# A change to a kernel

A Trainium2 kernel in raw Bass. Each change is traced through the code before it is run; then its result is given, and at the end why.

## The inputs

From the reference program:

~~~python
D_MODEL = 1024
BATCH = 1
SEQ = 128
DEPTH = 2
DEC_BATCH = 1
DEC_SEQ = 512
PAST_LEN = 128
GRID_W = 64
ATT_HEADS = 8
ATT_QK_DIM = 64
ATT_V_DIM = 2 * ATT_QK_DIM
ATT_QK_WIDTH = ATT_HEADS * 2 * ATT_QK_DIM
ATT_WIDTH = ATT_HEADS * ATT_V_DIM
ROPE_BASE = 10000.0
ROPE_AXIS_DIM = ATT_QK_DIM // 2
Q_BLOCK = 128
CONV_WIDTH = D_MODEL
CONV_K = 3
REC_HEADS = 8
REC_DK = 128
REC_DV = D_MODEL // REC_HEADS
REC_KW = REC_HEADS * REC_DK
REC_WIDTH = REC_HEADS * REC_DV
REC_CHUNK = 32
N_BRANCH = 3
PEER_HEADS = 8
PEER_N_KEYS = 128
PEER_N_EXPERTS = PEER_N_KEYS * PEER_N_KEYS
PEER_KEY_DIM = 256
PEER_HALF = PEER_KEY_DIM // 2
PEER_TOPK = 16
PEER_BLOCK = 128
LN_EPS = 1e-5
DEEPNORM_ALPHA = (2 * DEPTH) ** 0.25
DEEPNORM_BETA = (8 * DEPTH) ** -0.25
IN_SIZES = (ATT_QK_WIDTH, ATT_QK_WIDTH, ATT_WIDTH,
            CONV_WIDTH, CONV_WIDTH, CONV_WIDTH,
            REC_KW, REC_KW, REC_KW, REC_WIDTH, REC_WIDTH,
            N_BRANCH * D_MODEL)
W_IN_COLS = sum(IN_SIZES)
~~~

The reference program's inputs, by name, type and shape:

~~~text
x_prompt: float32 [1, 128, 1024]
x_sample: float32 [1, 512, 1024]
c: float32 [1, 1024]
cache_attn_k: float32 [1, 2, 128, 8, 128]
cache_attn_v: float32 [1, 2, 128, 8, 128]
state_hgrn: float32 [1, 2, 2, 8, 128, 128]
c_ctx: float32 [1024]
mod_w: float32 [2, 1024, 6144]
mod_b: float32 [2, 6144]
w_in: float32 [2, 1024, 14336]
attn_lambda: float32 [2, 4, 64]
attn_subln: float32 [2, 128]
conv_w: float32 [2, 3, 1024]
conv_b: float32 [2, 1024]
rec_lb: float32 [2, 2, 1024]
rec_norm: float32 [2, 128]
w_branch: float32 [2, 3, 1024, 1024]
w_out: float32 [2, 1024, 1024]
ln_g: float32 [2, 2, 1024]
ln_b: float32 [2, 2, 1024]
peer_wq: float32 [2, 1024, 2048]
peer_keys: float32 [2, 8, 2, 128, 128]
peer_u: float32 [2, 16384, 1024]
peer_v: float32 [2, 16384, 1024]
~~~

## The kernel

This version passes the check below. Parts that the changes do not touch are left out, as marked.

~~~python
import itertools
import math
from contextlib import ExitStack, contextmanager
import numpy as np
import concourse.bass as bass
from concourse import mybir
F32 = mybir.dt.float32
F32R = mybir.dt.float32r
U32 = mybir.dt.uint32
ALU = mybir.AluOpType
ACT = mybir.ActivationFunctionType
AX = mybir.AxisListType
P = 128
D = 1024
KT = D // P
DEPTH = 2
LAT = 512
CTX = 128
TOK = LAT + CTX
NB = TOK // P
CHUNK = 512
HALF = CHUNK // 2
HEADS = 8
QK = 64
# ... lines 25 to 27 left out
PH = 8
TOPK = 16
# ... lines 30 to 38 left out
def fresh(name):
    return f"{name}_{next(COUNT)}"
# ... lines 41 to 50 left out
def stage(nc, *names):
    with ExitStack() as ctx:
        sems = [ctx.enter_context(nc.semaphore(fresh(n))) for n in names]
# ... lines 54 to 56 left out
        with nc.Block(no_gpsimd_drain=True) as block:
            yield block, sems
# ... lines 59 to 61 left out
    def __init__(self, weights, act_split, channel_major, engine, evac, after_on=None, after=None, after_all=False):
        self.weights, self.act_split, self.channel_major = weights, act_split, channel_major
        self.engine, self.evac, self.after_on, self.after, self.after_all = engine, evac, after_on, after, after_all
        self.tiles = HALF // P if channel_major else NB
class Turn:
    def __init__(self, rows, out_split, column, ident):
        self.rows, self.out_split, self.column, self.ident = rows, out_split, column, ident
        self.tiles = NB
# ... lines 70 to 95 left out
def projections(nc, name, jobs, ring, beside=None, then=None):
    beside = beside or Beside()
    weighted = [job for job in jobs if isinstance(job, Job)]
    runs = [(job, e) for job in jobs for e in ((0, 1) if isinstance(job, Job) else (None,))]
# ... lines 100 to 103 left out
    tiles = [(r, m) for r, (job, e) in enumerate(runs) for m in range(job.tiles)]
# ... lines 105 to 107 left out
    with ExitStack() as ctx:
# ... lines 109 to 111 left out
        with stage(nc, f"{name}_w0", f"{name}_w1", f"{name}_tile", f"{name}_free0", f"{name}_free1",
# ... lines 113 to 127 left out
            def pieces(i):
# ... lines 129 to 146 left out
            def _(pe):
                for t, (r, m) in enumerate(tiles):
# ... lines 149 to 171 left out
                    for at, toks in spans:
                        for k in range(KT):
# ... lines 174 to 177 left out
                            for n, (w, x) in enumerate(((wh, xh), (wh, xl), (wl, xh))):
                                w_ap, x_ap = w[:, k, w_cols], x[:, k, toks]
                                lhs, rhs = (w_ap, x_ap) if job.channel_major else (x_ap, w_ap)
                                cols = TOK // 2 if job.channel_major else HALF
# ... lines 182 to 196 left out
            def _(act):
                def split(i):
                    for p, (k0, k1) in enumerate(pieces(i)):
# ... lines 200 to 206 left out
                for r, (job, e) in enumerate(runs):
                    if isinstance(job, Turn):
                        for t, b in tiles_of(r):
                            act.wait_ge(tile_done, t + 1)
                            act.activation(job.out_split[0][:, :, b * P:(b + 1) * P], eight(psum[t % 4]), ACT.Copy,
                                           scale=job.column).then_inc(turn_high, 1)
# ... lines 213 to 222 left out
            def _(dve):
                def split(i):
                    for p, (k0, k1) in enumerate(pieces(i)):
# ... lines 226 to 231 left out
                for r, (job, e) in enumerate(runs):
                    if isinstance(job, Turn):
                        for t, b in tiles_of(r):
                            at = slice(b * P, (b + 1) * P)
                            dve.wait_ge(turn_high, turns_to[r] + b + 1)
                            nc.vector.scalar_tensor_tensor(job.out_split[1][:, :, at], eight(psum[t % 4]), job.column,
                                                           job.out_split[0][:, :, at].bitcast(F32), ALU.mult, ALU.subtract).then_inc(slot_free[t % 4], 1)
# ... lines 239 to 251 left out
            def _(pool):
                beside.prepare(pool)
                step = Steps(pool, pool_steps)
                for t, (r, m) in enumerate(tiles):
# ... lines 256 to 262 left out
MOD_GROUPS = 4
FIRST_CHUNKS = 2 * D // CHUNK
# ... lines 265 to 268 left out
def mod_store(eng, T, l, i, pieces, stored, n=1):
    rows = T["mod_rows"][l, :, CHUNK * i:CHUNK * (i + n)].rearrange("a q (i g n) -> g (a q) i n", g=MOD_GROUPS, n=P)
    for g in range(MOD_GROUPS):
        eng.dma_start(rows[g], pieces[32 * g:32 * g + 2]).then_inc(stored, 16)
def mod_row(T, l, cond, part):
    return T["mod_rows"][bass.ds(l, 1), cond, part * D:(part + 1) * D].to_broadcast([P, D])
def mod_multiply(nc, out, csilu, weights):
    for k in range(KT):
        for g in range(MOD_GROUPS):
            last = nc.tensor.matmul(out[32 * g:32 * (g + 1), :], csilu[:, k, :], weights[:, k, g * P:(g + 1) * P], start=k == 0, stop=k == KT - 1)
    return last
def begin(nc, T, h_split, ident, ring, main, room):
    high, low = h_split
    with ExitStack() as ctx:
        def sb(name, shape, dt=F32):
            return ctx.enter_context(nc.sbuf_tensor(fresh(name), shape, dt))
        lb_in, rows = sb("lb_in", [2, DEPTH, D]), sb("lb_out", [2, DEPTH, 2, D])
        top, total, sel = sb("lb_top", [2, 1, D]), sb("lb_total", [2, D]), sb("lb_sel", [2, DEPTH])
        cond, csilu = sb("mod_cond", [P, KT, 2]), sb("mod_csilu", [P, KT, 32])
        pieces = sb("mod_pieces", [P, FIRST_CHUNKS, P])
        more = sb("mod_w", [P, KT, CHUNK])
# ... lines 290 to 293 left out
        ps_mod = ctx.enter_context(nc.psum_tensor(fresh("mod_ps"), [P, FIRST_CHUNKS * P], F32))
        psum = [ctx.enter_context(nc.psum_tensor(fresh(f"mt_ps{i}"), [P, D], F32)) for i in range(2)]
        with stage(nc, *[f"be_w{i}" for i in range(FIRST_CHUNKS)], "be_cond", "be_lb", "be_x", "be_copied", "be_bias", "be_vec", "be_zero", "be_silu",
                   "be_tile", "be_sum", "be_rows", "be_exp", "be_dve", "be_lbrows", "be_lbout", "be_mod", "be_tp", "be_high", "be_low", "be_first") as (block, sems):
            w_loaded = sems[0:FIRST_CHUNKS]
            (cond_in, lb_loaded, x_in, copied, bias_in, vec_in, zeroed, silu_done, tile_done, summed, rows_out, exped, dve_steps,
             lb_ready, lb_out, modulated, transposed, high_done, low_done, first_in) = sems[FIRST_CHUNKS:]
            @block.sync
            def _(sp):
                sp.dma_start(cond[:], T["cond"]).then_inc(cond_in, 16)
                sp.dma_start(bufs[0], mod_weights(T, slice(0, 1), 0)).then_inc(w_loaded[0], 16)
                sp.dma_start(lb_in[:], T["rec_lb"].rearrange("j d n -> d j n")).then_inc(lb_loaded, 16)
                sp.dma_start(sel[:], T["sel"][0:2, :]).then_inc(lb_loaded, 16)
                for i in range(1, FIRST_CHUNKS):
                    sp.dma_start(bufs[i], mod_weights(T, slice(0, 1), i)).then_inc(w_loaded[i], 16)
                sp.dma_start(pieces[:], mod_bias(T, slice(0, 1), 0, FIRST_CHUNKS)).then_inc(bias_in, 16)
                sp.dma_start(ident[:], T["ident"]).then_inc(copied, 16)
# ... lines 311 to 314 left out
                sp.dma_start(T["mod_silu"], csilu[:]).then_inc(rows_out, 16)
                sp.wait_ge(summed, 1)
                mod_store(sp, T, slice(0, 1), 0, pieces, rows_out, FIRST_CHUNKS)
# ... lines 318 to 323 left out
                sp.dma_start(T["lb_rows"].rearrange("d l a n -> d (l a n)"), rows[:].rearrange("p l a n -> p (l a n)")).then_inc(lb_out, 16)
# ... lines 325 to 330 left out
            def _(pool):
                nc.gpsimd.memset(csilu[:], 0.0).then_inc(zeroed, 1)
            @block.scalar
            def _(act):
                act.wait_ge(zeroed, 1)
                act.wait_ge(cond_in, 16)
                act.activation(csilu[:, :, 0:2], cond[:], ACT.Silu).then_inc(silu_done, 1)
                act.wait_ge(dve_steps, 2)
                act.activation(lb_in[:], lb_in[:], ACT.Exp).then_inc(exped, 1)
# ... lines 340 to 344 left out
            def _(pe):
                pe.wait_ge(silu_done, 1)
                for i in range(FIRST_CHUNKS):
                    pe.wait_ge(w_loaded[i], 16)
                    mod_multiply(nc, ps_mod[:, i * P:(i + 1) * P], csilu, bufs[i]).then_inc(tile_done, 1)
                pe.wait_ge(copied, 16)
                for b in range(NB):
# ... lines 352 to 354 left out
                    for k in range(KT):
                        last = nc.tensor.transpose(psum[b % 2][:, k * P:(k + 1) * P], xb[b][:, k * P:(k + 1) * P], ident[:])
                    last.then_inc(transposed, 1)
            @block.vector
            def _(dve):
# ... lines 360 to 364 left out
                dve.wait_ge(exped, 1)
# ... lines 366 to 368 left out
                for j in range(DEPTH):
                    step(V.tensor_scalar(rows[:, j, 0, :], total[:], sel[:, j:j + 1], None, ALU.mult))
                    last = V.tensor_scalar(rows[:, j, 1, :], rows[:, j, 0, :], -1.0, 1.0, ALU.mult, ALU.add)
# ... lines 372 to 374 left out
                flat_pieces = pieces[:].rearrange("p i n -> p (i n)")
                V.tensor_tensor(flat_pieces, ps_mod[:], flat_pieces, ALU.add).then_inc(summed, 1)
# ... lines 377 to 379 left out
                for b in range(NB + 1):
# ... lines 381 to 384 left out
                    if b > 0:
                        dve.wait_ge(high_done, b)
                        cols = slice((b - 1) * P, b * P)
                        low_part(nc, low[:, :, cols], psum[(b - 1) % 2][:].rearrange("p (k t) -> p k t", k=KT), high[:, :, cols]).then_inc(low_done, 1)
def merge_jobs(nc, l, T, branch, h_split, branch_split, sig, merged_t, merged_split=None):
# ... lines 390 to 394 left out
    def product(c):
        def evac(eng, ps, m, step):
# ... lines 397 to 400 left out
            if merged_split is None:
# ... lines 402 to 410 left out
def half_cols(c, half):
    return slice(c * CHUNK + half * HALF, c * CHUNK + (half + 1) * HALF)
def w_in(T, l, c):
    return T["w_in"][bass.ds(l, 1), c].rearrange("a p k n -> (a p) k n")
class ConvBeside(Beside):
# ... lines 416 to 420 left out
    def prepare(self, pool):
        for p0, p1 in ((0, 1), (LAT + 1, LAT + 3), (TOK + 3, TOK + 4)):
# ... lines 423 to 426 left out
def conv_branch(nc, l, T, h_split, u, y, merged_t, ring):
    with ExitStack() as ctx:
        cw = ctx.enter_context(nc.sbuf_tensor(fresh("conv_w_sb"), [P, KT, 4], F32))
        out_split = [ctx.enter_context(nc.sbuf_tensor(fresh(f"conv_out_{part}"), [P, KT, TOK], F32R)) for part in ("high", "low")]
        beside = ConvBeside(nc, cw, T["conv"][bass.ds(l, 1)].rearrange("a p k n -> (a p) k n"), u)
        parts = [(0, 0, TOK // 2, 1), (512, TOK // 2, LAT, 1 + TOK // 2), (512 + LAT - TOK // 2, LAT, TOK, LAT + 3)]
        def keep_c(c):
            def evac(eng, ps, m, step):
                return nc.scalar.activation(token_pair(y[:, 4 * c + m, 0:TOK]), bank_pair(ps), ACT.Copy)
            return evac
        def times_c(c):
            def evac(eng, ps, m, step):
# ... lines 439 to 441 left out
                for at, t0, t1, p0 in parts:
                    last = nc.vector.tensor_tensor(u[:, t, p0:p0 + t1 - t0], ps[:, at:at + t1 - t0], y[:, t, t0:t1], ALU.mult)
# ... lines 444 to 449 left out
        def times_b(c):
            def evac(eng, ps, m, step):
                t = 4 * c + m
                for at, t0, t1, p0 in parts:
                    last = nc.vector.tensor_tensor(y[:, t, p0:p0 + t1 - t0], ps[:, at:at + t1 - t0], y[:, t, p0:p0 + t1 - t0], ALU.mult)
                step(last)
                pads = ((0, LAT, 1), (LAT, TOK, LAT + 3))
# ... lines 457 to 463 left out
        gates, products = merge_jobs(nc, l, T, 1, h_split, out_split, u[:, :, 0:TOK], merged_t)
# ... lines 465 to 468 left out
class RotationBeside(Beside):
    names = ("tables", "lam", "cache", "lamsum")
    def __init__(self, nc, ctx, T, l, o_tok, room):
        def sb(name, shape):
            return ctx.enter_context(nc.sbuf_tensor(fresh(name), shape, F32))
        self.nc, self.T, self.one = nc, T, bass.ds(l, 1)
        self.cos, self.sin, self.turned = o_tok[:, 0, 0:LAT], o_tok[:, 0, LAT:2 * LAT], o_tok[:, 1, 0:LAT]
        self.k_new, self.v_old, self.old = room[:, 0:D], room[:, D:2 * D], room[:, 2 * D:3 * D]
        self.kc = self.old.rearrange("p (h j) -> p h j", h=HEADS)
        self.lam_in, self.lam_pr, self.lam = sb("att_lam_in", [P, 4, QK]), sb("att_lam_pr", [P, 2, QK]), sb("att_lam", [P, 4])
        self.neg_lam, self.lam0 = sb("att_neg_lam", [P, 1]), sb("att_lam0", [P, DEPTH])
    def load(self, sp):
# ... lines 481 to 484 left out
        sp.dma_start(self.lam_in[:], T["lam"][self.one].rearrange("a x d -> a (x d)").to_broadcast([P, 4 * QK]).rearrange("p (x d) -> p x d", x=4)).then_inc(lam, 16)
    def finish(self, sp):
        sp.wait_ge(self.low_done, self.split_of(5))
        sp.dma_start(self.kc, self.T["kc"][self.one].rearrange("a p h j -> (a p) h j")).then_inc(self.S[2], 16)
        sp.dma_start(self.v_old, self.T["vc"][self.one].rearrange("a p n -> (a p) n")).then_inc(self.S[2], 16)
        sp.wait_ge(self.S[2], 32)
    def vector_first(self, dve, step):
        dve.wait_ge(self.S[1], 32)
        step(self.nc.vector.tensor_tensor(self.lam_pr[:], self.lam_in[:, 0:4:2, :], self.lam_in[:, 1:4:2, :], ALU.mult))
        self.nc.vector.tensor_reduce(self.lam[:, 0:2], self.lam_pr[:], AX.X, ALU.add).then_inc(self.S[3], 1)
    def scalar_after_half(self, act, i):
        if i == 0:
            act.wait_ge(self.S[3], 1)
            act.activation(self.lam[:, 2:4], self.lam[:, 0:2], ACT.Exp)
    def rotate(self, step, x, first):
        V = self.nc.vector
        if first:
            step.eng.wait_ge(self.S[0], 32)
        step(V.stream_shuffle(self.turned, x, HALF_TURN))
        V.tensor_tensor(self.turned, self.turned, self.sin, ALU.mult)
        step.mark(V.tensor_tensor(x, x, self.cos, ALU.mult))
        step.eng.wait_ge(step.sem, step.base + step.n)
        step(V.tensor_tensor(x, x, self.turned, ALU.add))
def attention(nc, l, T, h_split, o_tok, v_tok, ring, ident):
    with ExitStack() as ctx:
        def sb(name, shape):
            return ctx.enter_context(nc.sbuf_tensor(fresh(name), shape, F32))
        q_t, k_t = sb("att_q", [P, HEADS, TOK]), sb("att_k", [P, HEADS, TOK])
        beside = RotationBeside(nc, ctx, T, l, o_tok, ring[1][:].rearrange("p k n -> p (k n)"))
        def channel(dst, c, scale):
            def evac(eng, ps, m, step):
                return nc.scalar.activation(token_pair(dst[:, 4 * c + m, :]), bank_pair(ps), ACT.Copy, scale=scale)
            return evac
        def rotate(dst, c):
            def after(step, m, half):
                beside.rotate(step, dst[:, 4 * c + half * (HALF // P) + m, 0:LAT], c == 0 and half == 0 and m == 0)
            return after
        def token(dst, c):
            def evac(eng, ps, m, step, half):
                return nc.vector.tensor_copy(dst[:, m, half_cols(c, half)], ps[:, 0:HALF])
            return evac
        projections(nc, "qkv",
                    [Job(w_in(T, l, ZQ + c), h_split, True, "scalar", channel(q_t, c, -SCALE), "vector", rotate(q_t, c)) for c in range(2)]
                    + [Job(w_in(T, l, ZK + c), h_split, True, "scalar", channel(k_t, c, 1.0), "vector", rotate(k_t, c)) for c in range(2)]
                    + [Job(w_in(T, l, ZV + c), h_split, False, "vector", token(v_tok, c)) for c in range(2)], ring, beside)
        attention_core(nc, l, T, q_t, k_t, v_tok, o_tok, ring, ident, beside)
def attention_core(nc, l, T, q_t, k_t, v_tok, o_tok, ring, ident, beside):
    BLOCKS, KEYS = NB, LAT + CTX
    UNITS = HEADS * BLOCKS
    with ExitStack() as ctx:
# ... lines 535 to 543 stand in the diff
        ps_o = ctx.enter_context(nc.psum_tensor(fresh("att_ps_o"), [P, 512], F32))
        PIECES = MOD_CHUNKS if l + 1 < DEPTH else MOD_CHUNKS - FIRST_CHUNKS
        csilu, pieces = sb("att_csilu", [P, KT, 32]), [sb(f"att_piece{j}", [P, P]) for j in range(2)]
        MOD_UNITS = (2, BLOCKS - 1)
        def where(n):
            return n // BLOCKS, n % BLOCKS
        def piece_at(n):
            h, u = where(n)
            i = len(MOD_UNITS) * h + MOD_UNITS.index(u) if u in MOD_UNITS else PIECES
            return i if i < PIECES else None
        def piece_place(i):
# ... lines 555 to 563 stand in the diff
            (scored, biased, exped, mixed, transposed,
             pt_ready, pv_done, o_out, dve_steps, kn_done, k_out, silu_in, mod_in, bias_in, mod_done, mod_summed, *mod_stored) = sems
            @block.sync
            def _(sp):
                one = bass.ds(l, 1)
                sp.dma_start(csilu[:], T["mod_silu"]).then_inc(silu_in, 16)
                def store_piece(i):
                    sp.wait_ge(mod_summed, i + 1)
                    mod_store(sp, T, *piece_place(i), pieces[i % 2][:].unsqueeze(1), mod_stored[i % 2])
                for i in range(PIECES):
                    if i:
                        sp.wait_ge(mod_done, i)
                    sp.dma_start(ring[0][:], mod_weights(T, *piece_place(i))).then_inc(mod_in, 16)
                    if i:
                        store_piece(i - 1)
                    if i >= 2:
                        sp.wait_ge(mod_stored[i % 2], 16 * MOD_GROUPS * (i // 2))
                    sp.dma_start(pieces[i % 2][:].unsqueeze(1), mod_bias(T, *piece_place(i))).then_inc(bias_in, 16)
                sp.wait_ge(mod_done, PIECES)
                sp.dma_start(ring[0][:], w_in(T, l, ZG)).then_inc(k_out, 16)
                store_piece(PIECES - 1)
                sp.dma_start(T["new_v"][one].rearrange("a p n -> (a p) n"), v_tok[:, NB - 1, :]).then_inc(k_out, 16)
                sp.wait_ge(kn_done, HEADS)
                sp.dma_start(T["new_k"][one].rearrange("a p n -> (a p) n"), k_new).then_inc(k_out, 16)
                sp.wait_ge(k_out, 48)
                for j in range(2):
                    sp.wait_ge(mod_stored[j], 16 * MOD_GROUPS * (PIECES // 2))
            @block.tensor
            def _(pe):
                def modulate(n):
                    i = piece_at(n)
                    if i == 0:
                        pe.wait_ge(silu_in, 16)
                    pe.wait_ge(mod_in, 16 * (i + 1))
                    if i:
                        pe.wait_ge(mod_summed, i)
# ... lines 600 to 620 stand in the diff
                    pe.wait_ge(pt_ready, n + 1)
                    if n:
                        pe.wait_ge(o_out, n)
                    if u == 0:
                        nc.tensor.transpose(ps_o[:, P:2 * P], k_t[:, h, LAT:TOK], ident[:])
                    blocks = [0, 1, 2, 3, NB] if u < BLOCKS - 1 else [NB - 1]
                    for b, vb in enumerate(blocks):
                        rows = v_old[:, h * P:(h + 1) * P] if vb == NB else v_tok[:, vb, h * P:(h + 1) * P]
                        last = nc.tensor.matmul(ps_o[:, 0:P], prob_t[n % 2][:, b * P:(b + 1) * P], rows,
# ... lines 630 to 652 stand in the diff
                    act.wait_ge(transposed, n + 1)
                    if n >= 2:
# ... lines 655 to 677 stand in the diff
                def store(n):
                    h, u = where(n)
# ... lines 680 to 686 stand in the diff
                    V.tensor_tensor(pieces[i % 2][:], ps_mod[:, 0:P], pieces[i % 2][:], ALU.add).then_inc(mod_summed, 1)
# ... lines 688 to 703 stand in the diff
        def sb(n, shape):
            return ctx.enter_context(nc.sbuf_tensor(fresh(f"{name}_{n}"), shape, F32))
        self.nc, self.o_tok, self.scratch, self.weight, self.factor = nc, o_tok, scratch, weight, factor
        self.column, self.fac = sb("column", [P, 1]), sb("fac", [P, 1])
        self.ms, self.rstd = sb("ms", [P, NB * HEADS]), sb("rstd", [P, NB * HEADS])
    @property
    def ready(self):
        return self.S[3]
    def load(self, sp):
        sp.dma_start(self.column[:], self.weight).then_inc(self.S[0], 16)
        if self.factor is not None:
            sp.dma_start(self.fac[:], self.factor).then_inc(self.S[0], 16)
    def vector_first(self, dve, step):
        V, ms_done, root_done = self.nc.vector, self.S[1], self.S[2]
        for b in range(NB):
            step(V.tensor_tensor(self.scratch, self.o_tok[:, b, :], self.o_tok[:, b, :], ALU.mult))
            step(V.tensor_reduce(self.ms[:, b * HEADS:(b + 1) * HEADS], self.scratch.rearrange("p (h v) -> p h v", h=HEADS), AX.X, ALU.add))
        V.tensor_scalar(self.ms[:], self.ms[:], 1.0 / P, EPS, ALU.mult, ALU.add).then_inc(ms_done, 1)
        dve.wait_ge(self.S[0], 16 if self.factor is None else 32)
        if self.factor is not None:
            step(V.tensor_scalar(self.column[:], self.column[:], self.fac[:], None, ALU.mult))
        dve.wait_ge(root_done, 1)
        step(V.reciprocal(self.rstd[:], self.rstd[:]))
        self.normalise(step)
    def normalise(self, step):
        pass
    def scalar_after_half(self, act, i):
        if i == 0:
            act.wait_ge(self.S[1], 1)
            act.activation(self.rstd[:], self.ms[:], ACT.Sqrt).then_inc(self.S[2], 1)
class AttentionBeside(NormBeside):
    def normalise(self, step):
        for b in range(NB):
            o = self.o_tok[:, b, :].rearrange("p (h v) -> p h v", h=HEADS)
            self.nc.vector.tensor_tensor(o, o, self.rstd[:, b * HEADS:(b + 1) * HEADS].unsqueeze(2).to_broadcast([P, HEADS, P]),
                                         ALU.mult).then_inc(self.ready, 1)
class ScanHead:
    def __init__(self, ctx, nc, d):
        def sb(name, shape, dt=F32):
            return ctx.enter_context(nc.sbuf_tensor(fresh(f"scan{d}_{name}"), shape, dt))
        self.levels, self.suffix = sb("levels", [P, (LEVELS + 1) * P], F32R), sb("suffix", [P, P], F32R)
# ... lines 745 to 747 left out
class BoundsBeside(Beside):
    names = ("bounds", "consts", "clamped", "logs", "loghigh", "rest")
    def __init__(self, nc, T, d, lb, rows, kk, block, head, halves):
        self.nc, self.T, self.d, self.lb, self.rows, self.kk, self.head = nc, T, d, lb, rows, kk, head
        self.first, self.n_halves = kk[:, block, 0:D // 2], halves
        self.spare = [kk[:, b, D // 2:D] for b in (0, 1, 2)]
    def load(self, sp):
        T, d, head = self.T, self.d, self.head
        for j in range(2):
            sp.dma_start(self.lb[:, j, :], self.rows(j)).then_inc(self.S[0], 16)
# ... lines 758 to 788 left out
def recurrent_branch(nc, l, T, h_split, q_t, o_tok, kk, ring, ident):
    with ExitStack() as ctx:
        i_tok = ctx.enter_context(nc.sbuf_tensor(fresh("rec_i"), [P, NB, D], F32))
        def channel(c):
            def evac(eng, ps, m, step):
                return nc.scalar.activation(token_pair(q_t[:, 4 * c + m, :]), bank_pair(ps), ACT.Silu)
# ... lines 795 to 799 left out
        for d, first in enumerate((RFF, RFB)):
            with ExitStack() as bounds:
                head = ScanHead(bounds, nc, d)
                loop = bounds.enter_context(ExitStack())
                lb = loop.enter_context(nc.sbuf_tensor(fresh(f"rec_bounds{d}"), [P, 2, D], F32))
# ... lines 805 to 808 left out
                def refine(c):
                    def after(step, m, half):
                        at = half_cols(c, half)
                        step(nc.gpsimd.tensor_tensor(kk[:, m, at], kk[:, m, at], lb[:, 1, at], ALU.mult))
                        step.mark(nc.gpsimd.tensor_tensor(kk[:, m, at], kk[:, m, at], lb[:, 0, at], ALU.add))
# ... lines 814 to 824 left out
                scan(nc, l, T, d, q_t, i_tok, kk, o_tok, ring, ident, w_in(T, l, (RFB, RG)[d]), head)
def recurrent_out(nc, l, T, h_split, o_tok, sig, merged_t, ring, ident):
    with ExitStack() as ctx:
        branch_split = [ctx.enter_context(nc.sbuf_tensor(fresh(f"rec_out_{part}"), [P, KT, TOK], F32R)) for part in ("high", "low")]
        gate = merged_t[:].rearrange("p k t -> p (k t)").rearrange("p (b n) -> p b n", b=NB)
        beside = NormBeside(nc, ctx, "recm", o_tok, sig.rearrange("p k t -> p (k t)")[:, 0:D],
# ... lines 831 to 835 left out
        def times_gate(c):
            def after(step, m, half):
                for j in range(2):
                    h = 4 * c + 2 * half + j
                    at = slice(h * P, (h + 1) * P)
                    last = nc.vector.scalar_tensor_tensor(o_tok[:, m, at], o_tok[:, m, at], beside.rstd[:, m * HEADS + h:m * HEADS + h + 1],
                                                          gate[:, m, at], ALU.mult, ALU.mult)
# ... lines 843 to 847 left out
        turn = Turn(o_tok, branch_split, beside.column[:, 0:1], ident)
        projections(nc, "recm", jobs + [gates[0], turn, gates[1]] + products, ring, beside, w_in(T, l, ZC))
class MixerEnd(AttentionBeside):
    names = (*NormBeside.names, "gate", "gb", "vec", "raw", *[f"residual{b}" for b in range(NB)])
    def load_last(self, gate, gate_rows, turn, residual, x_rows, products, spare, gb_rows, vec, vec_rows, raw, raw_rows):
        self.gate, self.gate_rows, self.turn = gate, gate_rows, turn
        self.residual, self.x_rows, self.products = residual, x_rows, products
        self.spare, self.gb_rows, self.vec, self.vec_rows, self.raw, self.raw_rows = spare, gb_rows, vec, vec_rows, raw, raw_rows
    def finish(self, sp):
        gate_in, gb_in, vec_in, raw_in, *x_in = self.S[4:]
        sp.wait_ge(self.tile_done, self.through(self.turn)[1])
# ... lines 859 to 882 left out
def attention_out(nc, l, T, h_split, o_tok, sig, merged_t, x_tok, norm, rows, ring, ident):
    with ExitStack() as ctx:
        branch_split = [ctx.enter_context(nc.sbuf_tensor(fresh(f"att_out_{part}"), [P, KT, TOK], F32R)) for part in ("high", "low")]
        scratch = sig[:, KT // 2:, :].rearrange("p k t -> p (k t)")[:, 0:D]
        beside = MixerEnd(nc, ctx, "attm", o_tok, scratch, T["subln"][bass.ds(l, 1), :].rearrange("a p -> p a"),
                          T["lam_keep"][bass.ds(l, 1)].rearrange("a p n -> (a p) n"))
        gates, products = merge_jobs(nc, l, T, 0, h_split, branch_split, sig, merged_t, h_split)
        turn = Turn(o_tok, branch_split, beside.column[:, 0:1], ident)
        gate, spare = o_tok[:, 0:2, :], o_tok[:, 2:NB, :]
        stats, mv = norm
        def evac(c):
            def f(eng, ps, m, step, half):
                cols = half_cols(c, half)
# ... lines 896 to 899 left out
                step(nc.vector.tensor_tensor(ps[:, 0:HALF], ps[:, 0:HALF], gate[:, m // (NB - 1), cols], ALU.mult))
                x = x_tok[:, m, cols]
# ... lines 902 to 915 left out
        beside.load_last(gate, lambda cond: mod_row(T, l, cond, 2), turn, x_tok, rows, products[1],
                         spare, lambda j: T[("ln_g", "ln_b")[j]][bass.ds(l, 1), 0, :].to_broadcast([P, D]),
                         mod_rows_of(ring[0]), lambda cond, j: mod_row(T, l, cond, 3 + j), first, query_weights(T, l, 0))
        projections(nc, "attm", [gates[0], turn, gates[1]] + products + out, ring, beside)
# ... lines 920 to 923 left out
def scan(nc, l, T, d, q_t, i_tok, kk, o_tok, ring, ident, then, head):
    blocks = list(range(NB)) if d == 0 else list(range(NB - 1, -1, -1))
    G = HEADS // 2
    W = G * P
    UNITS, GROUPS = NB * HEADS, NB * HEADS // G
    SUB, COMPS = 32, 6
    CW = COMPS * SUB
    XW = LEVELS + 1
    LAST = LEVELS * P
    PAIRS, GP, BLOCK_PAIRS = UNITS // 2, G // 2, HEADS // 2
    OFF = 512
# ... lines 935 to 937 left out
    with ExitStack() as ctx:
        def sb(name, shape, dt=F32):
            return ctx.enter_context(nc.sbuf_tensor(fresh(f"scan{d}_{name}"), shape, dt))
# ... lines 941 to 952 left out
        ps_d = [ctx.enter_context(nc.psum_tensor(fresh(f"scan{d}_ps_d{j}"), [P, 1024], F32)) for j in range(2)]
        ps_a = ctx.enter_context(nc.psum_tensor(fresh(f"scan{d}_ps_a"), [P, 1024], F32))
        ps_o = [ctx.enter_context(nc.psum_tensor(fresh(f"scan{d}_ps_o{j}"), [P, 512], F32)) for j in range(2)]
        def cols(t, h, n=1):
            return t[:, h * P:(h + n) * P]
        def where(n):
            return blocks[n // HEADS], n % HEADS
        def heads(q):
            b, h = where(2 * q)
            return b, slice(h * P, (h + 2) * P)
# ... lines 963 to 969 left out
        def side_parts(g, i):
            view = sides[g % 2].rearrange("p (h a t) -> p h a t", h=G, a=XW)
            keys = k_tr[g % 3][:].rearrange("p (h t) -> p h t", h=G)
            queries = q_t[:, (g % 2) * G:(g % 2 + 1) * G, blocks[g // 2] * P:(blocks[g // 2] + 1) * P]
# ... lines 974 to 976 left out
            return halves(view[:, :, a, :]), halves(keys if i < LEVELS else queries)
        with stage(nc, "sc_in", "sc_gate", "sc_ln", "sc_high", "sc_low", "sc_span", "sc_exped", "sc_turned", "sc_kdec",
                   "sc_side", "sc_x", "sc_zero", "sc_a", "sc_w", "sc_o", "sc_state", "sc_dve", "sc_out",
                   "sc_rest", "sc_carried") as (block, sems):
            (loaded, gate_ready, ln_done, high_done, low_done, spans, exped, turned, kdec_done,
# ... lines 982 to 997 left out
            def _(pe):
                def turn(g):
                    x = turn_item(g)
                    ps = ps_d[x % 2]
                    if g:
                        pe.wait_ge(low_done, g)
                        pe.wait_ge(rest_ready, g)
                    if x >= 2:
                        pe.wait_ge(exped, x - 1)
                    for m, lfp in enumerate((lf_high, lf_low)):
                        nc.tensor.matmul(ps[:, 0:W], suffix[:], lfp[g % 2][:], start=m == 0, stop=m == 1)
                    for h in range(G):
                        last = nc.tensor.transpose(ps[:, 512 + h * P:512 + (h + 1) * P], cols(group(kk, g), h), ident[:])
                    last.then_inc(spans, 1)
                def span_sums(n):
                    x, g = span_item(n), n // G
                    if x >= 2:
                        pe.wait_ge(exped, x - 1)
                    for c in (0, 512):
                        for m, lfp in enumerate((lf_high, lf_low)):
                            last = nc.tensor.matmul(ps_d[x % 2][:, c:c + 512], cols(lfp[g % 2], n % G), levels[:, c:c + 512], start=m == 0, stop=m == 1)
# ... lines 1019 to 1023 left out
                def turn_behind(q):
                    if q < PAIRS and q % GP == 0 and q // GP + 1 < GROUPS:
                        turn(q // GP + 1)
                def pairs(q):
# ... lines 1028 to 1031 left out
                    for j in range(2):
                        b, h = where(2 * q + j)
# ... lines 1034 to 1037 left out
                        def far(t, width, a, s):
                            at = OFF + j * P + t * SUB
# ... lines 1040 to 1051 left out
                def outputs(q):
# ... lines 1053 to 1062 left out
                    for j in range(2):
                        b, h = where(2 * q + j)
                        o, s = cols(ps_o[q % 2], j), cols(ps_o[q % 2], 2 + j)
                        values = cols(i_tok[:, b, :], h)
# ... lines 1067 to 1085 left out
            def _(pool):
# ... lines 1087 to 1092 left out
                def carrying(q):
                    pool.wait_ge(exped, span_item(2 * q + 1) + 1)
# ... lines 1095 to 1097 left out
                    nc.gpsimd.tensor_tensor(carried[q % 2][:], xs[q % 2][:, :, LAST:], q_t[:, h:h + 2, b * P:(b + 1) * P], ALU.mult).then_inc(carry_ready, 1)
# ... lines 1099 to 1105 left out
            def _(act):
# ... lines 1107 to 1113 left out
                def rests(g):
# ... lines 1115 to 1118 left out
                    act.activation(k_dec[g % 3][:], ps_d[x % 2][:, 0:W], ACT.Exp).then_inc(turned, 1)
                    act.activation(k_tr[g % 3][:], ps_d[x % 2][:, 512:], ACT.Copy).then_inc(exped, 1)
                def side(g, first, last):
                    if first == 0:
                        act.wait_ge(exped, turn_item(g) + 1)
# ... lines 1124 to 1129 left out
                def exps(n):
                    x = span_item(n)
                    act.wait_ge(spans, x + 1)
                    if n >= 4:
                        act.wait_ge(a_done, n // 2 - 1)
                        act.wait_ge(carry_ready, n // 2 - 1)
                    act.activation(xs[n // 2 % 2][:, n % 2, :], ps_d[x % 2][:], ACT.Exp).then_inc(exped, 1)
# ... lines 1137 to 1154 left out
            def _(dve):
# ... lines 1156 to 1165 left out
                def side_of(q):
                    at = q % GP * 2 * XW * P
                    return sides[q // GP % 2][:, at:at + 2 * XW * P].rearrange("p (j x) -> p j x", j=2)
                def times(q):
                    x = xs[q % 2]
                    dve.wait_ge(exped, span_item(2 * q + 1) + 1)
# ... lines 1172 to 1184 left out
                def carry(q):
                    b, at = heads(q)
# ... lines 1187 to 1195 left out
                    if b == CTX_BLOCK:
                        V.tensor_copy(state_ctx[:, at], s).then_inc(s_done, 1)
# ... lines 1198 to 1220 left out
def experts(nc, l, T, h_split, h_tok, y_tok, r_tok, norm, early, small, ident, uv_in, ring, middle, x_to, w_next):
    units = NB * PH
    with ExitStack() as ctx:
        def sb(name, shape, dt=F32):
            return ctx.enter_context(nc.sbuf_tensor(fresh(name), shape, dt))
# ... lines 1226 to 1229 left out
        def carve(i, *shape):
            size = math.prod(shape)
            piece = small[i][:, used[i]:used[i] + size]
            used[i] += size
            return piece if len(shape) == 1 else piece.rearrange("p (a n) -> p a n", a=shape[0])
        keys, raw = carve(0, 2 * PH, P), carve(0, KT, HALF)
        raw_first = ring[1][:].rearrange("p k n -> p (k n)")[:, 0:KT * HALF].rearrange("p (k n) -> p k n", k=KT)
        n_tok = y_tok
        q_t = [carve(0, 2, 2 * P) for _ in range(2)]
# ... lines 1239 to 1266 left out
        ps_s = ctx.enter_context(nc.psum_tensor(fresh("ex_ps_s"), [P, 512], F32))
        ps_h = ctx.enter_context(nc.psum_tensor(fresh("ex_ps_h"), [P, D], F32))
        LEAD = 3
        def where(n):
            return n // NB, n % NB
# ... lines 1272 to 1274 left out
        with stage(nc, "ex_in", "ex_wraw", "ex_high", "ex_low", "ex_asked", "ex_turned", "ex_scored", "ex_udone", "ex_vdone", "ex_gelu",
# ... lines 1276 to 1286 left out
            def _(sp):
# ... lines 1288 to 1293 left out
                sp.dma_start(keys, T["peer_keys"][bass.ds(l, 1)].rearrange("a p s n -> (a p) s n")).then_inc(loaded, 16)
# ... lines 1295 to 1310 left out
                sp.wait_ge(scored, units)
# ... lines 1312 to 1348 left out
            def _(dve):
                V = nc.vector
                def choose(n, part):
# ... lines 1352 to 1358 left out
                    if part == 0:
                        dve.wait_ge(scored, n + 1)
                        V.tensor_copy(lists[:], ps_s[:, 0:2 * P].rearrange("p (a n) -> p a n", a=2)).then_inc(listed, 1)
# ... lines 1362 to 1447 left out
                def head_low_of(b):
                    cols = slice(b * P, (b + 1) * P)
                    dve.wait_ge(h_high, b + 1)
                    low_part(nc, h_split[1][:, :, cols], head_psum[b % 2][:].rearrange("p (k t) -> p k t", k=KT), h_split[0][:, :, cols]).then_inc(h_low, 1)
# ... lines 1452 to 1517 left out
                def new_low_of(b):
                    cols = slice(b * P, (b + 1) * P)
                    dve.wait_ge(new_high, b + 1)
                    low_part(nc, h_split[1][:, :, cols], new_psum[b % 2][:].rearrange("p (k t) -> p k t", k=KT), h_split[0][:, :, cols]).then_inc(new_low, 1)
# ... lines 1522 to 1587 left out
            def _(act):
# ... lines 1589 to 1594 left out
                def turn(n):
                    job = query_job(n)
                    b = where(n)[1]
                    width = 2 * P if b < NB - 1 else P
                    act.wait_ge(asked, job + 1)
                    if n == 0:
                        act.wait_ge(n_done, NB)
                    if n >= 5:
                        act.wait_ge(scored, n - 3 if b < NB - 1 else n - 2)
                    act.activation(q_t[job % 2][:, :, 0:width], ps_q[:, :, 0:width], ACT.Copy).then_inc(turned, 1)
                def rows_of(n):
                    if n < NB:
                        act.wait_ge(n_scaled, n + 1)
                    act.activation(ps_h[:], h_tok[:, where(n)[1], :], ACT.Copy).then_inc(rows_ready, 1)
                def soften(n):
# ... lines 1610 to 1612 left out
                    act.activation(soft[n % 2][:], centred[n % 4][:], ACT.Exp, accum_out=total[n % 2][:]).then_inc(soft_done, 1)
# ... lines 1614 to 1632 left out
                for n in range(units):
# ... lines 1634 to 1636 left out
                    for s in range(TOPK):
                        r, at = TOPK * n + s, slice(s, s + 1)
# ... lines 1639 to 1641 left out
                        act.activation(act_v[n % 2][:, at], dot[n % 2][:, at], ACT.Gelu).then_inc(gelu_done, 1)
# ... lines 1643 to 1645 left out
                        act.activation(wgt[n % 2][:, at], act_v[n % 2][:, at], ACT.Copy, scale=share[n % 2][:, at]).then_inc(weighed, 1)
# ... lines 1647 to 1649 left out
                        act.activation(diag[s % DIAGS], ident[:], ACT.Copy, scale=wgt[n % 2][:, at]).then_inc(diag_ready, 1)
# ... lines 1651 to 1664 left out
            def _(pe):
                def ask(n, sides=(0, 1)):
                    h, b = where(n)
                    width = 2 * P if b < NB - 1 else P
# ... lines 1669 to 1680 left out
                def score(n):
# ... lines 1682 to 1689 left out
                    last.then_inc(scored, 1)
# ... lines 1691 to 1745 left out
def trunk(nc, T, depth=DEPTH, stop=None):
    with ExitStack() as ctx:
        def sb(name, shape, dt=F32):
            return ctx.enter_context(nc.sbuf_tensor(fresh(name), shape, dt))
        ident = sb("ident", [P, P])
# ... lines 1751 to 1753 left out
        ring = [sb(f"ring{i}", [P, KT, CHUNK]) for i in range(2)]
# ... lines 1755 to 1762 left out
        uv_in = [ctx.enter_context(nc.semaphore(fresh(f"uv_in{s}"))) for s in range(TOPK // 2)]
        middle = token_rows(T["x_rows"])
        def rows(b):
            return T["y_sample"][b * P:(b + 1) * P, :] if b < NB - 1 else T["y_prompt"]
        begin(nc, T, h_split, ident, ring, main, rooms)
        for l in range(depth):
# ... lines 1769 to 1773 left out
            with ExitStack() as peer:
                early = [peer.enter_context(nc.sbuf_tensor(fresh(f"early{i}"), [P, KT, CHUNK], F32)) for i in range(2)]
                small = peer.enter_context(nc.sbuf_tensor(fresh("peer_small"), [P, 2 * D], F32))
                experts(nc, l, T, h_split, by_token(rooms[0]), y_tok, by_token(rooms[1]), norm, early, (flat(rooms[1]), small), ident, uv_in, ring, middle, rows,
                        T["w_first"][bass.ds(l + 1, 1)].rearrange("a p k n -> (a p) k n") if l + 1 < depth else None)
def constants():
# ... lines 1780 to 1793 left out
    for p in range(P):
        at = p // 32 * 32
# ... lines 1796 to 1802 left out
    for c in range(P):
        axis, place = (c % QK) // half, c % half
# ... lines 1805 to 1860 left out
~~~

## The check

Each version is built for the chip and then run in the instruction-level simulator with its race detector on. The run must end, and the outputs must be finite and agree with the reference within bounds. A version can fail by a data race, a semaphore race, a deadlock, NaN or inf, wrong values, a read of memory that it has not written, or a refusal by the build. The simulator fills memory that was never written with NaN and refuses most reads of bytes that still belong to an earlier tile.

## Change 1, to the kernel above

~~~diff
--- before.py
+++ after.py
@@ -535,9 +535,9 @@
         def sb(name, shape):
             return ctx.enter_context(nc.sbuf_tensor(fresh(name), shape, F32))
         k_new, v_old, kc, lam, neg_lam, lam0 = beside.k_new, beside.v_old, beside.kc, beside.lam, beside.neg_lam, beside.lam0
-        prob = [sb(f"att_p{i}", [P, 2, KEYS]) for i in range(2)]
+        prob = [sb(f"att_p{i}", [P, 2, KEYS]) for i in range(3)]
         prob_t = [sb(f"att_pt{i}", [P, KEYS]) for i in range(2)]
-        bias, rs, ri, ratio = sb("att_bias", [P, 2, 2]), sb("att_rs", [P, 2, 2]), sb("att_ri", [P, 2, 2]), sb("att_ratio", [P, 2])
+        bias, rs, ri, ratio = sb("att_bias", [P, 2, 2]), sb("att_rs", [P, 2, 2]), sb("att_ri", [P, 3, 2]), sb("att_ratio", [P, 2])
         ps_mod = ctx.enter_context(nc.psum_tensor(fresh("att_ps_mod"), [P, 512], F32))
         ps_s = ctx.enter_context(nc.psum_tensor(fresh("att_ps_s"), [P, 2, 1024], F32))
         ps_t = ctx.enter_context(nc.psum_tensor(fresh("att_ps_t"), [P, 1024], F32))
@@ -555,9 +555,9 @@
             return (bass.ds(l, 1), i + FIRST_CHUNKS) if i + FIRST_CHUNKS < MOD_CHUNKS else (bass.ds(l + 1, 1), i + FIRST_CHUNKS - MOD_CHUNKS)
         def width(n):
             return KEYS if where(n)[1] < BLOCKS - 1 else CTX
-        def keys_of(n, rows):
+        def keys_of(n):
             h, u = where(n)
-            return [k_t[rows, h, 0:LAT], kc[rows, h, :]] if u < BLOCKS - 1 else [k_t[rows, h, LAT:TOK]]
+            return [(0, k_t[:, h, 0:LAT]), (LAT, kc[:, h, :])] if u < BLOCKS - 1 else [(0, k_t[:, h, LAT:TOK])]
         with stage(nc, "ac_score", "ac_bias",
                    "ac_exp", "ac_mixed", "ac_tp", "ac_ptc", "ac_pv", "ac_out", "ac_dve", "ac_knt", "ac_kout",
                    "ac_silu", "ac_modw", "ac_modb", "ac_modtile", "ac_modsum", "ac_modout0", "ac_modout1") as (block, sems):
@@ -600,21 +600,20 @@
                     mod_multiply(nc, ps_mod[:, 0:P], csilu, ring[0]).then_inc(mod_done, 1)
                 def scores(n):
                     h, u = where(n)
-                    for m in range(2):
-                        if n:
-                            pe.wait_ge(exped, 2 * (n - 1) + m + 1)
-                        rows, at = slice(QK * m, QK * m + QK), 0
-                        for keys in keys_of(n, rows):
-                            cols = keys.shape[-1]
-                            last = nc.tensor.matmul(ps_s[:, m, at:at + cols], q_t[rows, h, u * P:(u + 1) * P], keys, start=True, stop=True)
-                            at += cols
-                        last.then_inc(scored, 1)
+                    if n:
+                        pe.wait_ge(exped, 2 * n)
+                    for at, keys in keys_of(n):
+                        for m in range(2):
+                            rows = slice(QK * m, QK * m + QK)
+                            last = nc.tensor.matmul(ps_s[:, m, at:at + keys.shape[-1]], q_t[rows, h, u * P:(u + 1) * P], keys[rows, :],
+                                                    start=True, stop=True)
+                    last.then_inc(scored, 1)
                 def turn(n):
                     pe.wait_ge(mixed, n + 1)
                     if n:
                         pe.wait_ge(pt_ready, n)
                     for kb in range(width(n) // P):
-                        last = nc.tensor.transpose(ps_t[:, kb * P:(kb + 1) * P], prob[n % 2][:, 0, kb * P:(kb + 1) * P], ident[:])
+                        last = nc.tensor.transpose(ps_t[:, kb * P:(kb + 1) * P], prob[n % 3][:, 0, kb * P:(kb + 1) * P], ident[:])
                     last.then_inc(transposed, 1)
                 def values(n):
                     h, u = where(n)
@@ -630,23 +629,22 @@
                                                 start=b == 0, stop=b == len(blocks) - 1)
                     last.then_inc(pv_done, 1)
                 scores(0)
-                for n in range(UNITS):
-                    h, u = where(n)
+                for n in range(UNITS + 2):
                     if n + 1 < UNITS:
                         scores(n + 1)
-                    if n:
-                        values(n - 1)
-                    if piece_at(n) is not None:
+                    if 1 <= n <= UNITS:
+                        turn(n - 1)
+                    if n >= 2:
+                        values(n - 2)
+                    if n < UNITS and piece_at(n) is not None:
                         modulate(n)
-                    turn(n)
-                values(UNITS - 1)
             @block.scalar
             def _(act):
                 def exps(n):
                     w = width(n)
                     for m in range(2):
                         act.wait_ge(biased, 2 * n + m + 1)
-                        act.activation(prob[n % 2][:, m, 0:w], ps_s[:, m, 0:w], ACT.Exp, bias=bias[:, n % 2, m:m + 1], scale=-1.0,
+                        act.activation(prob[n % 3][:, m, 0:w], ps_s[:, m, 0:w], ACT.Exp, bias=bias[:, n % 2, m:m + 1], scale=-1.0,
                                        accum_out=rs[:, n % 2, m:m + 1]).then_inc(exped, 1)
                 def take(n):
                     w = width(n)
@@ -655,23 +653,24 @@
                         act.wait_ge(pv_done, n - 1)
                     act.activation(prob_t[n % 2][:, 0:w], ps_t[:, 0:w], ACT.Copy).then_inc(pt_ready, 1)
                 exps(0)
-                for n in range(UNITS):
+                for n in range(UNITS + 1):
                     if n + 1 < UNITS:
                         exps(n + 1)
-                    take(n)
+                    if n:
+                        take(n - 1)
             @block.vector
             def _(dve):
                 V = nc.vector
                 step = Steps(dve, dve_steps)
                 def minima(n):
+                    dve.wait_ge(scored, n + 1)
                     for m in range(2):
-                        dve.wait_ge(scored, 2 * n + m + 1)
                         V.tensor_reduce(bias[:, n % 2, m:m + 1], ps_s[:, m, 0:width(n)], AX.X, ALU.min).then_inc(biased, 1)
                 def mix(n):
-                    w, inv, pr = width(n), ri[:, n % 2, :], prob[n % 2]
+                    w, inv, pr = width(n), ri[:, n % 3, :], prob[n % 3]
                     dve.wait_ge(exped, 2 * n + 2)
-                    if n >= 2:
-                        dve.wait_ge(o_out, n - 1)
+                    if n >= 3:
+                        dve.wait_ge(o_out, n - 2)
                     step(V.reciprocal(inv, rs[:, n % 2, :]))
                     step(V.scalar_tensor_tensor(ratio[:, n % 2:n % 2 + 1], inv[:, 1:2], neg_lam[:], rs[:, n % 2, 0:1], ALU.mult, ALU.mult))
                     V.scalar_tensor_tensor(pr[:, 0, 0:w], pr[:, 1, 0:w], ratio[:, n % 2:n % 2 + 1], pr[:, 0, 0:w], ALU.mult, ALU.add).then_inc(mixed, 1)
@@ -680,7 +679,7 @@
                     dve.wait_ge(pv_done, n + 1)
                     if u == 0:
                         V.tensor_copy(k_new[:, h * P:(h + 1) * P], ps_o[:, P:2 * P]).then_inc(kn_done, 1)
-                    V.tensor_scalar(o_tok[:, u, h * P:(h + 1) * P], ps_o[:, 0:P], ri[:, n % 2, 0:1], None, ALU.mult).then_inc(o_out, 1)
+                    V.tensor_scalar(o_tok[:, u, h * P:(h + 1) * P], ps_o[:, 0:P], ri[:, n % 3, 0:1], None, ALU.mult).then_inc(o_out, 1)
                 def take_piece(i):
                     dve.wait_ge(bias_in, 16 * (i + 1))
                     dve.wait_ge(mod_done, i + 1)
@@ -688,16 +687,15 @@
                 step(V.tensor_tensor(neg_lam[:], lam[:, 3:4], lam[:, 2:3], ALU.subtract))
                 step(V.tensor_tensor(neg_lam[:], neg_lam[:], lam0[:, bass.ds(l, 1)], ALU.subtract))
                 minima(0)
-                for n in range(UNITS):
-                    h, u = where(n)
+                for n in range(UNITS + 2):
                     if n + 1 < UNITS:
                         minima(n + 1)
-                    mix(n)
-                    if n:
-                        store(n - 1)
-                    if piece_at(n) is not None:
+                    if n < UNITS:
+                        mix(n)
+                    if n >= 2:
+                        store(n - 2)
+                    if n < UNITS and piece_at(n) is not None:
                         take_piece(piece_at(n))
-                store(UNITS - 1)
 class NormBeside(Beside):
     names = ("column", "ms", "root", "ready")
     def __init__(self, nc, ctx, name, o_tok, scratch, weight, factor):
~~~

### Trace

1. The diff, hunk by hunk.
- Allocations: `prob` goes from 2 to 3 buffers of [P, 2, 640]; `ri` goes to [P, 3, 2]. `bias`, `rs`, `ratio` and `prob_t` keep two slots.
- `keys_of` returns (offset, all 128 partitions) pairs.
- `scores`: one wait `exped >= 2n`, `m` is the inner loop, `scored` rises once per unit. `turn` reads `prob[n % 3]`.
- PE loop: trip n runs scores(n+1), turn(n-1), values(n-2), modulate(n), with `UNITS` = 40.
- ACT: `exps` writes `prob[n % 3]`; trip n runs exps(n+1), take(n-1).
- DVE: `minima` waits `scored >= n+1`; `mix` uses slot n % 3 and waits `o_out >= n-2`; `store` reads `ri[:, n % 3, 0:1]`; trip n runs minima(n+1), mix(n), store(n-2), take_piece.

2. Space. The third `prob` adds 2 × 640 × 4 = 5120 bytes per partition, and `ri` adds 8. The allocations of `trunk` are left out, so no total can be formed. PSUM is unchanged at 1+4+2+1 = 8 banks.

3. Operands of `scores`. `ps_s[:, m, :]` is 4 KiB, two banks per m. Offset 0 with 512 columns fills the first, and offset 512 with 128 columns lies in the second. `keys[rows, :]` and `q_t[rows, ...]` both start at partition 64m with 64 rows.
- Can two row tiles now write one bank at once? The Trainium skill, "PSUM — Partial Sum Buffer", warns that different row tiles writing one bank collide. Here m=0 (rows 0-63) writes only banks 0 and 1 of `ps_s`, and m=1 only banks 2 and 3, so interleaving never joins them.
- Does one increment cover all four matmuls? The Trainium skill, "TensorE: Matmul & The Clock Gate", states that matmuls end in program order and that one increment on the last is sound.

4. Counts. `scored` ends at 40 and minima(39) waits for 40. `biased` and `exped` still rise twice per unit; scores(39) waits for 78 of 80. On PE, trip 40 runs turn(39) and values(38), and trip 41 runs values(39). ACT trip 40 runs take(39). DVE trip 41 runs store(39). Every unit is covered once.

5. Deadlock? The orders are:
- PE: s0, s1, [s2 t0], [s3 t1 v0 mod], [s4 t2 v1] ...
- ACT: e0, e1, [e2 k0], [e3 k1], [e4 k2] ...
- DVE: min0, [min1 mix0], [min2 mix1], [min3 mix2 st0 piece], [min4 mix3 st1] ...

s(n+1) needs e(n), from ACT trip n-1, which needs min(n) from DVE trip n-1. t(n-1) needs mix(n-1) from DVE trip n-1 and `pt_ready >= n-1`, which is k(n-2) from ACT trip n-1. That take needs t(n-2) from PE trip n-1 and `pv_done >= n-3`, which is v(n-4) from PE trip n-2.

v(n-2) needs k(n-2) and `o_out >= n-2`, which is st(n-3) from DVE trip n-1. st(n-2) needs v(n-2) from PE trip n, and take_piece needs modulate(n) from the same PE trip. PE trip n depends only on trips n-1 of the other engines and on the SP loads, whose waits on `mod_done` and `mod_summed` name earlier pieces. No cycle forms.

6. `ps_s` reuse. scores(n) waits `exped >= 2n`, both exps of unit n-1. Each of those waited on `biased`, so the reduces of n-1 are finished too. minima(n) m=1 reads banks 2-3 while exps(n) m=0 reads banks 0-1, and exps m=1 waits `biased >= 2n+2` first. No two engines share a bank.

7. `prob[n % 3]`: can exps(n) overwrite what turn(n-3) still reads? For n=3, e3 writes slot 0 and t0 reads it. ACT runs k0 before e3, and k0 has `act.wait_ge(transposed, n + 1)` = 1, so t0 is complete. For n=20, k17 in trip 18 precedes e20 in trip 19 and waits `transposed >= 18`, which is t17 on slot 2. For n=39, k36 covers t36. turn(n-3) itself waited `mixed >= n-2`, so the writes of mix(n-3) are covered as well.

8. `bias[:, n % 2]`. minima(n) rewrites what exps(n-2) read. It waits `scored >= n+1`, and scores(n) waited `exped >= 2n`, which includes unit n-2. The chain closes it.

9. `rs[:, n % 2]`: can exps(n+2) overwrite it before mix(n) has read it? Both `reciprocal(inv, rs...)` and the `ratio` op read it, each wrapped in `step`. exps(n+2) waits `biased >= 2n+5`, raised by minima(n+2), the DVE function right after mix(n). For n=0, min2 follows mix0, and e2 waits `biased >= 5`.
- The body of `Steps` is left out. `rotate` shows `step.mark(...)` followed by a hand-written `wait_ge(step.sem, step.base + step.n)`, so `step` is the form that increments and waits, and `mix` chains dependent reads on it.
- Both reads of `rs` are therefore complete before the third op of mix(n) and before minima(n+2).
- The other route, through take, now reaches only mix(n-1): e(n+2) follows k(n-1). The `step` waits, with the wait on `biased`, carry this order.

10. `ratio[:, n % 2]`. mix(n) rewrites the scalar that the last op of mix(n-2) read, and that op has no `step` wait. Is there a chain? mix(n) waits `exped >= 2n+2`. e(n) follows k(n-3) on ACT, and that route, through take, covers only mix(n-3). On PE, s(n) precedes t(n-2), so `scored` does not help either. `o_out >= n-2` is st(n-3), issued directly after mix(n-1) and thus after mix(n-2) on the in-order DVE queue. In between lie the `step` waits of mix(n-1), on DVE ops issued later than the reader. For n=2, the two steps of mix1 lie between the last op of mix0 and the write. The order rests on same-engine completion behind those waits.

11. `ri[:, n % 3]`. mix(n) rewrites the slot that store(n-3) read. For n=3, `o_out >= 1` is st0. For n=39, `o_out >= 37` is st36 on slot 0. st(n-3) stands in DVE trip n-1, so the wait can be met. store(n) reads `ri` written by the stepped reciprocal of mix(n) two trips earlier, and mix(n+1) and mix(n+2) use the other two slots. The values are intact.

12. `ps_t`, `prob_t`, `ps_o`.
- turn(n) waits `pt_ready >= n`, so take(n-1) has left `ps_t`.
- take(n) waits `pv_done >= n-1`, so values(n-2) has left `prob_t[n % 2]`.
- values(n) waits `o_out >= n`, raised by the last op of store(n-1), and store(n) waits `pv_done >= n+1`.
- `kn_done` still reaches 8, at n = 0, 5, ..., 35.

13. `modulate` and `take_piece` stay on the units with u = 2 and u = 4, in the same order, under `mod_in`, `mod_summed`, `bias_in` and `mod_done`. `ps_mod` is its own bank, so moving modulate behind `turn` disturbs no accumulation group.

14. Weighing. No step found a fault that is certain. The riskiest new access is the write of `prob[n % 3]` by exps(n), closed by `act.wait_ge(transposed, n + 1)` in take(n-3). The two-slot `rs` and `ratio` come next, held by the `step` waits in `mix`. The 5 KiB of extra SBUF is an open risk that the printed lines cannot settle. The forecast is a pass.

Verdict before the run: it passes the check (chance of passing: 80 in 100).

### Result

The version passed the check. It also gave the right result on a Trainium2 chip.

## Why change 1 passed

A near version failed with a data race:

~~~text
PsumBankConflict: PSUM bank conflict (core 0): PE WRITE(att_ps_s_313) and the earlier PE WRITE(att_ps_s_313) both use PSUM bank 1, partitions 0-31, and nothing orders them: the earlier instruction is PE instruction #9354 and engine PE is only synchronized with PE instructions through #9352. PSUM collision: two Tensor Engine matmuls from different row tiles (stationary operands at SBUF partitions 64 and 0, tiling mode 64x128) write the same PSUM bank quadrant (partitions 0-127 and 0-127) without ordering. The PE array runs different row tiles of one tiling mode concurrently; on trn2 this is NRT error 1004 (PSUM_COLLISION) at 4 or more fp32 columns per matmul and silently wrong sums at 1-2 col [cut]
~~~

From that version to this one (the hunks that bear on the fault; 6 others are left out):

~~~diff
--- before.py
+++ after.py
@@ -536,13 +536,11 @@
             return ctx.enter_context(nc.sbuf_tensor(fresh(name), shape, F32))
         k_new, v_old, kc, lam, neg_lam, lam0 = beside.k_new, beside.v_old, beside.kc, beside.lam, beside.neg_lam, beside.lam0
-        prob = [sb(f"att_p{i}", [P, 2, KEYS]) for i in range(2)]
+        prob = [sb(f"att_p{i}", [P, 2, KEYS]) for i in range(3)]
         prob_t = [sb(f"att_pt{i}", [P, KEYS]) for i in range(2)]
         bias, rs, ri, ratio = sb("att_bias", [P, 2, 2]), sb("att_rs", [P, 2, 2]), sb("att_ri", [P, 3, 2]), sb("att_ratio", [P, 2])
-        BANK = 512
-        ps_s = ctx.enter_context(nc.psum_tensor(fresh("att_ps_s"), [P, 4 * KEYS], F32))
-        ps_t = ctx.enter_context(nc.psum_tensor(fresh("att_ps_t"), [P, 2 * BANK], F32))
-        ps_last = ctx.enter_context(nc.psum_tensor(fresh("att_ps_mod"), [P, BANK], F32))
-        ps_o = [ps_t[:, KEYS + j * P:KEYS + (j + 1) * P] for j in range(2)]
-        ps_k, ps_mod = ps_last[:, P:2 * P], ps_last[:, 0:P]
+        ps_mod = ctx.enter_context(nc.psum_tensor(fresh("att_ps_mod"), [P, 512], F32))
+        ps_s = ctx.enter_context(nc.psum_tensor(fresh("att_ps_s"), [P, 2, 1024], F32))
+        ps_t = ctx.enter_context(nc.psum_tensor(fresh("att_ps_t"), [P, 1024], F32))
+        ps_o = ctx.enter_context(nc.psum_tensor(fresh("att_ps_o"), [P, 512], F32))
         PIECES = MOD_CHUNKS if l + 1 < DEPTH else MOD_CHUNKS - FIRST_CHUNKS
         csilu, pieces = sb("att_csilu", [P, KT, 32]), [sb(f"att_piece{j}", [P, P]) for j in range(2)]
@@ -558,16 +556,7 @@
         def width(n):
             return KEYS if where(n)[1] < BLOCKS - 1 else CTX
-        def place(n, m):
-            at = (n % 2 * 2 + m) * KEYS
-            return slice(at, at + width(n))
-        def keys_of(n, m):
+        def keys_of(n):
             h, u = where(n)
-            rows, at = slice(QK * m, QK * m + QK), place(n, m).start
-            for keys in [k_t[rows, h, 0:LAT], kc[rows, h, :]] if u < BLOCKS - 1 else [k_t[rows, h, LAT:TOK]]:
-                k, size = 0, keys.shape[-1]
-                while k < size:
-                    cols = min(size - k, BANK - at % BANK)
-                    yield at, keys[:, k:k + cols]
-                    k, at = k + cols, at + cols
+            return [(0, k_t[:, h, 0:LAT]), (LAT, kc[:, h, :])] if u < BLOCKS - 1 else [(0, k_t[:, h, LAT:TOK])]
         with stage(nc, "ac_score", "ac_bias",
                    "ac_exp", "ac_mixed", "ac_tp", "ac_ptc", "ac_pv", "ac_out", "ac_dve", "ac_knt", "ac_kout",
@@ -609,15 +598,14 @@
                     if i:
                         pe.wait_ge(mod_summed, i)
-                    mod_multiply(nc, ps_mod, csilu, ring[0]).then_inc(mod_done, 1)
+                    mod_multiply(nc, ps_mod[:, 0:P], csilu, ring[0]).then_inc(mod_done, 1)
                 def scores(n):
                     h, u = where(n)
-                    if n >= 2:
-                        pe.wait_ge(exped, 2 * (n - 1))
-                    for pieces in itertools.zip_longest(*[list(keys_of(n, m)) for m in range(2)]):
-                        for m, piece in enumerate(pieces):
-                            if piece is not None:
-                                at, keys = piece
-                                last = nc.tensor.matmul(ps_s[:, at:at + keys.shape[-1]], q_t[QK * m:QK * m + QK, h, u * P:(u + 1) * P], keys,
-                                                        start=True, stop=True)
+                    if n:
+                        pe.wait_ge(exped, 2 * n)
+                    for at, keys in keys_of(n):
+                        for m in range(2):
+                            rows = slice(QK * m, QK * m + QK)
+                            last = nc.tensor.matmul(ps_s[:, m, at:at + keys.shape[-1]], q_t[rows, h, u * P:(u + 1) * P], keys[rows, :],
+                                                    start=True, stop=True)
                     last.then_inc(scored, 1)
                 def turn(n):
~~~

The most fragile place is the new loop order in `scores`. `for m in range(2)` is now innermost, so matmuls with stationary operands at partitions 0 and 64 alternate with no wait between them.

The rule stands in the Trainium skill, "PSUM — Partial Sum Buffer", and the message agrees: matmuls from different row tiles of one tiling mode must not write one bank and quadrant without ordering.

The line that keeps it is `ps_s` of shape `[P, 2, 1024]`, written as `ps_s[:, m, at:at + keys.shape[-1]]`. Each m owns 1024 fp32 columns, two whole banks: m=0 has banks 0-1 of `ps_s` and m=1 has banks 2-3.

The near version packed `[P, 4 * KEYS]` with `at = (n % 2 * 2 + m) * KEYS`. For unit 0, m=0 covers columns 0-639 and m=1 covers 640-1279, so both reach the second bank, columns 512-1023. `zip_longest` issues m=0 at 0 (512 columns), m=1 at 640 (384 columns), then m=0 at 512 (128 columns). The last two are likely the pair in the message: bank 1, partitions 64 and 0, the earlier one #9354.

The deeper pipeline holds because `prob[n % 3]` is rewritten only after take(n-3) has passed `act.wait_ge(transposed, n + 1)`, and `ri` only after `dve.wait_ge(o_out, n - 2)`.

The trace in hindsight. Step 3 decided it: it asked whether two row tiles share a bank and closed the question with banks 0-1 against banks 2-3. Steps 7 and 11 closed the three-slot reuse. Step 9 calls minima(n+2) the DVE function right after mix(n), but from n = 2 on store(n-2) stands between them; its conclusion is not affected. Step 10 is false where it says that `scored` does not help. For n = 2 to 38, minima(n+1) runs before mix(n) and waits for s(n+1), which follows t(n-2) on PE, and t(n-2) waited `mixed >= n-1`, so mix(n-2) is complete. For n = 39, `o_out >= 37` leads through st36 to v36, which follows t37 on PE.

Step 14 ranked the `prob` write as the riskiest access, while the near version's run points to the interleaved writes of `ps_s`.

Steps 9 and 10 rested on the left-out body of `Steps`, inferred from `rotate`. Step 2 could form no total, since the allocations of `trunk` are left out. The result settles both for this build: the 5128 added bytes fit, and the race detector accepted the order on `rs` and `ratio`.

To carry over. When a change interleaves matmuls whose stationary operands start at different partitions, or repacks their PSUM output, convert each output range into 512-column banks and check that no bank and quadrant is written by two row tiles of one tiling mode without a wait or an explicit drain between them.
